# A change to a kernel

A Trainium2 kernel in Tile. Each change is traced through the code before it is run; then its result is given, and at the end why.

## The inputs

From the reference program:

~~~python
D_MODEL = 1024
BATCH = 1
SEQ = 512
DEPTH = 2
GRID_W = 64
CTX_LEN = 256
A_GROUPS = 4
A_GROUP_DIM = 128
A_WIDTH = A_GROUPS * A_GROUP_DIM
B_WIDTH = 512
CONV_WIDTH = 31
CONV_PAD = (CONV_WIDTH - 1) // 2
AB_IN = A_WIDTH + 2 * B_WIDTH
AB_MIX = A_WIDTH + B_WIDTH
C_HEADS = 4
C_KV_HEADS = 2
C_GROUP = C_HEADS // C_KV_HEADS
C_HEAD_DIM = 128
C_WIDTH = C_HEADS * C_HEAD_DIM
C_KV_WIDTH = C_KV_HEADS * C_HEAD_DIM
D_HEADS = 4
D_NOPE = 128
D_ROPE = 64
D_V = 128
Q_LORA = 384
KV_LORA = 256
D_WIDTH = D_HEADS * D_V
CD_IN = C_WIDTH + 2 * C_KV_WIDTH + Q_LORA + KV_LORA + D_ROPE
CD_SPLITS = [C_WIDTH, C_WIDTH + C_KV_WIDTH, C_WIDTH + 2 * C_KV_WIDTH,
             C_WIDTH + 2 * C_KV_WIDTH + Q_LORA, C_WIDTH + 2 * C_KV_WIDTH + Q_LORA + KV_LORA]
CD_MIX = C_WIDTH + D_WIDTH
Q_BLOCK = 128
ROPE_THETA = 10000.0
N_GROUPS = 4
EXPERTS_PER_GROUP = 8
N_EXPERTS = N_GROUPS * EXPERTS_PER_GROUP
TOP_K = 2
EXPERT_FF = 512
EXPERT_BLOCK = 128
N_MOD = 6
RMS_EPS = 1e-6
~~~

The reference program's inputs, by name, type and shape:

~~~text
x: float32 [1, 512, 1024]
c: float32 [1, 1024]
ctx: float32 [1, 256, 1024]
c_ctx: float32 [1024]
mod_w: float32 [2, 1024, 6144]
mod_b: float32 [2, 6144]
norm_mix_g: float32 [2, 1024]
norm_ffn_g: float32 [2, 1024]
w_in_ab: float32 [1, 1024, 1536]
conv_w: float32 [1, 31, 512]
conv_b: float32 [1, 512]
conv_norm_g: float32 [1, 512]
w_out_ab: float32 [1, 1024, 1024]
w_in_cd: float32 [1, 1024, 1728]
q_norm_g: float32 [1, 128]
k_norm_g: float32 [1, 128]
cq_norm_g: float32 [1, 384]
ckv_norm_g: float32 [1, 256]
w_uq: float32 [1, 384, 768]
w_ukv: float32 [1, 256, 1024]
w_out_cd: float32 [1, 1024, 1024]
router_grp_w: float32 [2, 1024, 4]
router_grp_b: float32 [2, 4]
router_exp_w: float32 [2, 1024, 32]
router_exp_b: float32 [2, 32]
exp_w_gate: float32 [2, 32, 1024, 512]
exp_w_up: float32 [2, 32, 1024, 512]
exp_w_down: float32 [2, 32, 512, 1024]
final_norm_g: float32 [1024]
~~~

## The kernel

This version passes the check below. Parts that the changes do not touch are left out, as marked.

~~~python
import math
from contextlib import ExitStack
import concourse.bass as bass
import concourse.tile as tile
from concourse import mybir
F32 = mybir.dt.float32
F32R = mybir.dt.float32r
BF = mybir.dt.bfloat16
I32 = mybir.dt.int32
AF = mybir.ActivationFunctionType
ALU = mybir.AluOpType
AX = mybir.AxisListType
PSUM = bass.MemoryType.PSUM
P = 128
D = 1024
KD = D // P
NX = 512
NC_ = 256
NT = NX + NC_
EPS = 1e-6
FF = 512
NE = 32
SEG = ((0, NX), (NX, NC_))
# ... lines 24 to 27 left out
C_TOK = 57
C_G4 = 63
C_E8 = 67
C_ODD = 75
C_BLK = 83
C_TKL = 95
C_Q0 = 55
# ... lines 35 to 40 stand in the diff
    def __getattr__(self, name):
        f = getattr(self.eng, name)
        def run(*a, **k):
            i = f(*a, **k)
            self.tc.keep_in_program_order(i)
            return i
        return run
class Kern:
    def __init__(self, ctx, tc, A, out):
        self.ctx, self.tc, self.nc, self.A, self.out = ctx, tc, tc.nc, A, out
        self.n = 0
        self.dbg = None
        self.bg = []
        self.manual = False
        self.turn, self.whole, self.fixed = 7, True, False
    def nm(self, s):
        self.n += 1
# ... lines 58 to 64 stand in the diff
        return self.psg.tile([P, 512], F32, name=self.nm("psg"), tag="psg")
    def split(self, pool, src, shape, tag, eng="v", lo_tag=None, dep=None):
        nc = self.nc
        hi = pool.tile(list(shape), F32R, name=self.nm("hi"), tag=tag)
        lo = pool.tile(list(shape), F32R, name=self.nm("lo"), tag=lo_tag or tag)
        i = nc.scalar.activation(hi, src, AF.Copy)
        if dep is not None:
            self.after(i, dep.ins.name)
        if eng == "v":
            nc.vector.tensor_tensor(lo, src, hi, op=ALU.subtract)
# ... lines 75 to 83 left out
    def mm3(self, outs, lhs, rhss, start, stop):
        T = Pinned(self.tc, self.nc.tensor) if self.fixed else self.nc.tensor
        lh, ll = lhs
        n = len(outs)
        for o, (rh, rl) in zip(outs, rhss):
            T.matmul(o, lh, rh, start=start, stop=False)
        for o, (rh, rl) in zip(outs, rhss):
            T.matmul(o, lh, rl, start=False, stop=False)
        for o, (rh, rl) in zip(outs, rhss):
            T.matmul(o, ll, rh, start=False, stop=stop)
    def setup(self):
# ... lines 95 to 102 stand in the diff
        self.XT = []
        for k in range(KD):
            t = c.tile([P, NT], F32, name=f"xt{k}")
            self.XT.append(t)
        for k in range(KD):
            nc.sync.dma_start(out=self.XT[k], in_=A["xT"][k])
        self.cols = c.tile([P, NCOL], F32, name="cols")
        nc.sync.dma_start(out=self.cols, in_=A["cols"])
# ... lines 111 to 121 left out
        self.cst = c.tile([P, NCST], F32, name="cst")
        self.ident = self.cst[:, K_ID:K_ID + P]
# ... lines 124 to 126 left out
        dp = self.ctx.enter_context(tc.tile_pool(name="dram", bufs=1, space=bass.MemoryType.DRAM))
        self.h2d = [dp.tile([NT + 1, D], F32, name="h2d0"), dp.tile([NX + 1, D], F32, name="h2d1")]
        self.yd = [dp.tile([2 * NT, D], F32, name="yd0"), dp.tile([2 * NX, D], F32, name="yd1")]
# ... lines 130 to 133 left out
        for _ in self.mod_vec_g(*a):
# ... lines 135 to 138 left out
        held, po = [], None
# ... lines 140 to 154 left out
    def mod_mm(self, po, w, k, nt, pin=False):
# ... lines 156 to 163 left out
    def mod_fin(self, po, l, v, t0, nt, dep=None):
# ... lines 165 to 175 left out
        po = self.ps(True)
# ... lines 177 to 193 left out
    def rstd_g(self, pool, tag, src, segs, dim, more=0):
# ... lines 195 to 211 left out
        for _ in range(more):
# ... lines 213 to 229 left out
        for _ in range(n):
# ... lines 231 to 236 left out
    def norm_split(self, pool, tag, r, a, sh, segs, ks=range(KD), hp=None, htag=None):
        nc = self.nc
        n = segs[-1][0] + segs[-1][1]
        H, todo = [], []
        for k in [*ks, None]:
            if k is not None:
                t = pool.tile([P, n], F32, name=self.nm("nt"), tag=tag)
                hi = (hp or pool).tile([P, n], F32R, name=self.nm("hh"), tag=htag or tag)
# ... lines 245 to 252 left out
            if k is not None:
                todo = [(lo, t, slice(o, o + w), sh[:, k, v:v + 1], hi) for v, (o, w) in enumerate(segs)]
        return H
    def add_gated(self, m, ps, o, w, g, v):
        x = self.XT[m][:, o:o + w]
        self.nc.vector.scalar_tensor_tensor(x, ps[:, :w], g[:, m, v:v + 1], x, op0=ALU.mult, op1=ALU.add)
    def out_proj(self, *a):
        for _ in self.out_proj_g(*a):
# ... lines 261 to 278 left out
    def phase_a(self):
        nc, tc, A = self.nc, self.tc, self.A
        rt = ExitStack()
        rtp = rt.enter_context(tc.tile_pool(name="rtA", bufs=8, side="right"))
        stg = rt.enter_context(tc.tile_pool(name="stgA", bufs=4, side="right"))
        wsp = rt.enter_context(tc.tile_pool(name="wspA", bufs=6, side="right"))
        with ExitStack() as es:
            E = es.enter_context
# ... lines 287 to 293 left out
            H = []
# ... lines 295 to 382 left out
            pa = []
# ... lines 384 to 386 left out
                    x = act.tile([P, NT], F32, name=self.nm("pa"), tag="a3")
# ... lines 388 to 392 left out
            CX, CC = [], []
            for t in range(4):
                CX.append(rtp.tile([P, 516], F32, name=self.nm("tx"), tag="rt"))
                nc.sync.dma_start(out=CX[t], in_=A["dftx"][t])
            for t in range(2):
                CC.append(act.tile([P, 512], F32, name=self.nm("tc"), tag="a3"))
                nc.sync.dma_start(out=CC[t], in_=A["dftt"][t])
            Y, U = [], []
# ... lines 401 to 414 left out
            mid = [self.ps(True) for _ in range(2)]
            for po, ts, n, tab in ((mid[0], range(4), 258, CX), (mid[1], range(4, 6), 256, CC)):
                fourier([(po[32 * g:32 * g + 1], 0, g, slice(64, 65)) for g in range(4)], ts, n, tab)
            half = slice(0, 64), slice(64, P)
# ... lines 419 to 444 left out
            og = self.out_proj_g(stg, wsp, "w_out", range(4), Y, SEG, self.mod[0, 2], 0)
# ... lines 446 to 458 left out
            src = cv
# ... lines 460 to 494 left out
    def phase_c(self, pss):
        self.turn = 2
        nc, tc, A = self.nc, self.tc, self.A
        V, S, T = nc.vector, nc.scalar, nc.tensor
        rt = ExitStack()
        rtp = rt.enter_context(tc.tile_pool(name="rtC", bufs=8, side="right"))
        stg = rt.enter_context(tc.tile_pool(name="stgC", bufs=3, side="right"))
        wsp = rt.enter_context(tc.tile_pool(name="wspC", bufs=6, side="right"))
        with ExitStack() as es:
            E = es.enter_context
            pool = lambda n, b: E(tc.tile_pool(name=n, bufs=b, reuse_waits="tile"))
# ... lines 506 to 511 left out
                raw = stg.tile([P, n], F32, name=self.nm("wc"), tag="stg")
# ... lines 513 to 516 left out
            ahead = {i: wload("w_cd", i * D, (KD, P), self.squared) for i in order[:1]}
# ... lines 518 to 528 left out
            H = self.norm_split(a3, "a3", r, a1, self.mod[1, 0], SEG)
# ... lines 530 to 604 left out
            def trans_unit(u):
# ... lines 606 to 611 left out
                for b in range(2):
                    po = self.ps()
                    for j in range(3):
                        kt = 3 * b + j
# ... lines 616 to 620 left out
            def value_unit(u):
                hv, out, qh = u["half"], u["out"], u["qt"] // 2
                if qh == 0:
                    op, ot = u["pool"]
# ... lines 625 to 634 left out
            def units(q, k, vs, vc, scale, out, pool, **rope):
                us, half = [], None
                for qt in range(4):
                    if qt % 2 == 0:
                        half = {}
# ... lines 640 to 715 left out
            def mla_qr(hp):
# ... lines 717 to 720 left out
                for i in range(2):
                    own, other = slice(64 * i, 64 * i + 64), slice(64 - 64 * i, 128 - 64 * i)
# ... lines 723 to 781 left out
    def moe(self, l, segs, outp, rt, last=False):
        self.turn = 7 - l
        nc, tc, A = self.nc, self.tc, self.A
        V, S, T, G = nc.vector, nc.scalar, nc.tensor, nc.gpsimd
        n = segs[-1][0] + segs[-1][1]
        nt = n // P
        nv = len(segs)
        sh2, gate = self.mod[l, 3], self.mod[l, 5]
        h2d, yd = self.h2d[l], self.yd[l]
        vt = lambda t_: 0 if t_ < NX // P else 1
        with ExitStack() as es:
            E = es.enter_context
            ring = E(tc.tile_pool(name=f"ring{l}", bufs=7, reuse_waits="tile"))
            wp = E(tc.tile_pool(name=f"moep{l}", bufs=1, reuse_waits="tile"))
            shared = [None]
            def slot(w=4096, dt=F32):
                return ring.tile([P, w], dt, name=self.nm("ring"), tag="ring")
            def keep(shape, dt=F32, tag=None, bufs=1, q=0):
                nm = self.nm("mk")
                if tag is None:
                    return wp.tile([P] + list(shape), dt, name=nm, tag=nm)
                if shared[0] is not None:
                    if (tag, q) not in shared[0]:
                        shared[0][tag, q] = wk.tile([P] + list(shape), dt, name=nm, tag=tag, bufs=bufs)
                    return shared[0][tag, q]
                return wk.tile([P] + list(shape), dt, name=nm, tag=tag, bufs=bufs)
# ... lines 808 to 817 left out
            hs = slot()
            off = [0]
            sm = lambda *shape: carve(hs, off, *shape)
            a2 = self.mod_scale(l, 4, C_FFNG)
            zb = keep([256], BF)
            V.memset(zb, 0.0)
            iota = keep([P], BF)
            V.tensor_copy(iota, self.cst[:, K_IOTA:K_IOTA + P])
            nc.sync.dma_start(out=h2d[0:1, :].rearrange("o (p c) -> (o p) c", c=P), in_=zb[0:8].bitcast(F32))
            for a in range(2 * nt):
                nc.sync.dma_start(out=yd[P * a:P * a + P, :].rearrange("p (b c) -> p b c", c=P),
                                  in_=zb.bitcast(F32)[:, None, :].to_broadcast([P, KD, P]))
            rw, rb = sm(KD, 36), sm(36)
            nc.sync.dma_start(out=hs[:, 0:36 * (KD + 1)], in_=A["rw"][l])
            bck = lambda ap, w: ap[:, :, None].to_broadcast([P, KD, w])
            idb = self.ident[:, None, :].to_broadcast([P, KD, P])
            cb = sm(nv, 36)
            sm0 = off[0]
            ssum, sqb, qv = sm(n), sm(n), sm(nv, 36)
            rwa, rws = [], []
            for v in range(nv):
                rwa.append(sm(KD, 36))
            sm1 = off[0]
            for v in range(nv):
                rws.append(sm(KD, 36))
                V.tensor_tensor(rwa[v], rw, bck(a2[:, :, v], 36), op=ALU.mult)
                V.tensor_tensor(rws[v], rw, bck(sh2[:, :, v], 36), op=ALU.mult)
            da, dsh = [None] * nv, [None] * nv
            def diag(X, dst, col):
                X.tensor_tensor(dst, idb, bck(col, P), op=ALU.mult)
            def logit_shift():
                pcb = self.ps()
                for v in range(nv):
                    q = qv[:, v, :]
                    V.tensor_reduce(q, rws[v].rearrange("p k e -> p e k"), axis=AX.X, op=ALU.add)
                    V.tensor_tensor(q, q, rb, op=ALU.add)
                    T.matmul(pcb[:, 36 * v:36 * v + 36], self.ones, q, start=True, stop=True)
                V.tensor_copy(cb.rearrange("p v c -> p (v c)"), pcb[:, :36 * nv])
                off[0] = sm1
# ... lines 857 to 873 stand in the diff
                    next(lg_, None)
            pG = self.ps(True)
            T.matmul(pG[:, :37 * nt], zb[:, 0:P], zb[:, :37 * nt], start=True, stop=False)
            G3 = pG[:, :37 * nt].rearrange("p (t c) -> p t c", c=37)
            def stats(k):
                for t_ in range(nt):
                    T.matmul(G3[:, t_, 0:36], self.XT[k][:, P * t_:P * t_ + P], rwa[vt(t_)][:, k, :], start=False, stop=False)
                if k == 0:
                    S.activation(ssum, self.XT[k][:, :n], AF.Square)
# ... lines 883 to 887 left out
            for _ in outp():
                if m:
                    stats(m - 1)
                m += 1
                if m == 3:
                    load(6 if nv == 2 else 5)
                    logit_shift()
# ... lines 895 to 907 stand in the diff
                G.memset(xs, 0.0)
                G.memset(xg, 0.0)
            stats(KD - 1)
            if nv == 2:
                load(1)
            self.exp_set()
            shr = [keep([D], tag="xt", bufs=2) for _ in range(nv if nv == 2 else 0)]
            def shift_rows(v, hh):
                po = self.ps()
                T.matmul(po, self.ones, dsh[v][:, 4 * hh:4 * hh + 4, :].rearrange("p k c -> p (k c)"), start=True, stop=True)
# ... lines 918 to 924 stand in the diff
                    for q in range(4):
                        k = 4 * hh + q
                        if nv == 1:
                            T.transpose(po[:, P * q:P * q + P], self.XT[k][:, P * t_:P * t_ + P], self.ident)
                        else:
                            T.matmul(po[:, P * q:P * q + P], self.XT[k][:, P * t_:P * t_ + P], da[vt(t_)][:, k, :], start=True, stop=True)
                    pos_.append(po)
                tms[t_] = (tm, pos_, [])
            def evac(t_, hh, X):
                tm, pos_, done = tms[t_]
                cs_ = slice(512 * hh, 512 * hh + 512)
# ... lines 936 to 1002 left out
            og = sm(nt, 4)
# ... lines 1004 to 1025 left out
            RH = keep([2, nt, 192], BF)
# ... lines 1027 to 1076 left out
            for q in range(2):
                x = keep([nt, P], BF, tag="Sx", bufs=2)
                for t_ in range(nt):
                    V.tensor_scalar(x[:, t_, :], iota, pos[:, nt * q + t_:nt * q + t_ + 1], None, op0=ALU.is_equal)
                oh.append(x)
            V.tensor_tensor(rs, rk, ck, op=ALU.subtract)
            def placed(c):
                po = self.ps()
                for q in range(2):
                    for t_ in range(nt):
                        T.matmul(po[:, :c.stop - c.start], oh[q][:, t_, :], RH[:, q, t_, c], start=t_ == 0 and q == 0, stop=t_ == nt - 1 and q == 1)
                return po
# ... lines 1089 to 1102 stand in the diff
                eng[0] = nc.sync
            G.memset(RH[:, 0, :, 160:192], 0.0)
            G.tensor_scalar(RH[:, 1, :, 160:192], O[:, 1], float(n), None, op0=ALU.mult)
            ge = sm(nt, 4)
            V.tensor_tensor(ge, Gl, bc(gm, 4), op=ALU.subtract)
            S.activation(ge, ge, AF.Exp)
            ex = sm(nt)
            V.tensor_tensor(ex, m2, m1, op=ALU.subtract)
            S.activation(ex, ex, AF.Exp)
            gs = sm(nt)
# ... lines 1113 to 1126 left out
            pb = placed(slice(64, 192))
            tb = keep([32])
            V.tensor_reduce(tb, third(pb[:, 0:96]), axis=AX.X, op=ALU.add)
            def out_rows(dst, ids, choice):
                x = sm(ids.shape[-1])
                V.tensor_scalar(x, ids, 0.0, 8192.0, op0=ALU.is_lt, op1=ALU.mult)
                V.tensor_tensor(x, x, ids, op=ALU.add)
                V.tensor_tensor(dst, x, choice, op=ALU.add)
# ... lines 1135 to 1140 stand in the diff
                    pw = self.ps()
                    T.matmul(pw[:, :32], self.cst[:, K_PRM + P * q:K_PRM + P * q + P], tb, start=True, stop=True)
                    V.tensor_copy(wd[:, q], pw[:, :32])
            cnt = keep([32])
            V.tensor_copy(cnt, pc[:, :32])
            nbf = keep([4, 32])
            ov = keep([32])
            V.tensor_tensor(ov, cnt, capf, op=ALU.subtract)
            bm = keep([32, 12], tag="S")
            V.tensor_tensor(bm, ov[:, :, None].to_broadcast([P, 32, 12]), ccol(C_BLK, 12, 32), op=ALU.is_gt)
            V.tensor_reduce(nbf[:, 0], bm, axis=AX.X, op=ALU.add)
            V.tensor_tensor(nbf[:, 1], cnt, capf, op=ALU.min)
            V.tensor_scalar(nbf[:, 1], nbf[:, 1], 64.0, None, op0=ALU.is_gt)
            two = lambda q: nbf[:, q].rearrange("p (a b) -> p a b", b=2)
# ... lines 1155 to 1161 stand in the diff
            V, S, T, G = nc.vector, nc.scalar, Pinned(tc, nc.tensor), nc.gpsimd
            self.whole = False
            rsk = rs.rearrange("p (k t) -> p k t", k=2)
            def spill_ids(cur, c):
                pq = self.ps()
                for q in range(2):
                    d = rsk[:, q]
                    if cur is not None:
                        d = keep([nt], tag="rd")
                        V.tensor_scalar(d, rsk[:, q], cur, None, op0=ALU.subtract)
                    x = keep([nt, P], BF, tag="Sx", bufs=2)
                    V.tensor_tensor(x, self.cst[:, K_I64:K_I64 + P][:, None, :].to_broadcast([P, nt, P]), bc(d, P), op=ALU.is_equal)
                    for t_ in range(nt):
                        r_ = RH[:, q, t_, :][:, c]
                        T.matmul(pq[:, :r_.shape[-1]], x[:, t_, :], r_, start=q == 0 and t_ == 0, stop=q == 1 and t_ == nt - 1)
                return pq
            def spill_cols(f, i, pq, w):
                V.tensor_reduce(f[:, 0], pq[:, 0:2 * w].rearrange("p (h e) -> p e h", h=2), axis=AX.X, op=ALU.add)
                V.tensor_copy(i[:, 0], f[:, 0])
                V.tensor_scalar(f[:, 0], f[:, 0], -1.0, None, op0=ALU.add)
                V.tensor_reduce(f[:, 1], third(pq[:, 2 * w:5 * w]), axis=AX.X, op=ALU.add)
                V.tensor_scalar(f[:, 2], f[:, 0], 0.0, 8192.0, op0=ALU.is_lt, op1=ALU.mult)
                V.tensor_tensor(f[:, 2], f[:, 2], f[:, 0], op=ALU.add)
                V.tensor_tensor(i[:, 1], f[:, 2], pq[:, 5 * w:6 * w], op=ALU.add)
# ... lines 1186 to 1195 stand in the diff
                xt = keep([KD, np_], tag=tag, bufs=bufs)
                for hh in range(2):
                    po = self.ps()
                    for q in range(4):
                        k = 4 * hh + q
                        T.transpose(po[:, np_ * q:np_ * q + np_], src[rows, P * k:P * k + P], self.ident[rows, rows])
                    dst = xt[:, 4 * hh:4 * hh + 4, :]
                    sv = po[:, :4 * np_].rearrange("p (q c) -> p q c", q=4)
                    if nv == 1:
                        for q in range(4):
                            k = 4 * hh + q
                            if hh:
                                V.tensor_scalar(xt[:, k, :], po[:, np_ * q:np_ * q + np_], a2[:, k, 0:1], sh2[:, k, 0:1], op0=ALU.mult, op1=ALU.add)
                            else:
                                S.activation(xt[:, k, :], po[:, np_ * q:np_ * q + np_], AF.Identity, bias=sh2[:, k, 0:1], scale=a2[:, k, 0:1])
                    elif hh:
                        V.tensor_copy(dst, sv)
# ... lines 1213 to 1248 stand in the diff
                    d, p = dst[64 * i:64 * i + 64, 512 * dh:512 * dh + 512], pd[64 * dh:64 * dh + 64, :]
                    if add:
                        V.tensor_tensor(d, p, d, op=ALU.add)
                    else:
                        S.activation(d, p, AF.Copy)
            def combine(ms, yh, yl, sel):
                for m in ms:
                    pss = [self.ps() for _ in segs]
                    for z, y in enumerate((yh, yl)):
                        for p, (o, w) in zip(pss, segs):
                            T.matmul(p[:, :w], y(m), sel(m)[:, o:o + w], start=z == 0, stop=z == 1)
                    for v, (p, (o, w)) in enumerate(zip(pss, segs)):
                        self.add_gated(m, p, o, w, gate, v)
            def spill_gather(e, ids):
                G.indirect_dma_start(
                    out=xs[half(e % 2)], out_offset=None, in_=h2d,
                    in_offset=bass.IndirectOffsetOnAxis(ap=ids[0:64], axis=0),
                    bounds_check=n, oob_is_err=False)
            def spill_sel(so, h, idc):
                V.tensor_scalar(so[h], self.cst[h, K_IOTA:K_IOTA + n], idc[h], None, op0=ALU.is_equal)
# ... lines 1269 to 1275 stand in the diff
                    S.activation(ys[half(e % 2), cs_], p, AF.Copy)
                scatter(ys[half(e % 2)], rows[0:64])
            def spill_split(e, parts, yh, yl):
                for cs_, p in parts:
                    S.activation(yh[half(e % 2), cs_], p, AF.Copy)
                for cs_, p in parts:
                    V.tensor_tensor(yl[half(e % 2), cs_], p, yh[half(e % 2), cs_], op=ALU.subtract)
            def clear(i, *ts):
                for t in ts:
                    G.memset(t[half(i)].bitcast(F32), 0.0)
            def spill_combine(h, so, yh, yl):
                combine(range(KD), lambda m: yh[h, P * m:P * m + P], lambda m: yl[h, P * m:P * m + P], lambda m: so[h, :])
            def scatter(y, rows):
                G.indirect_dma_start(
                    out=yd, out_offset=bass.IndirectOffsetOnAxis(ap=rows, axis=0), in_=y, in_offset=None,
                    bounds_check=2 * n - 1, oob_is_err=False)
            def spill_rest(e, W, blocks, ys, direct):
# ... lines 1293 to 1295 left out
                with tc.For_i(0, blocks, 1):
                    V.tensor_scalar(cur, cur, 64.0, None, op0=ALU.add)
                    pq = spill_ids(cur, slice(e, 192, 32))
                    io, ii = keep([3, 1], tag="rio"), keep([2, 1], I32, tag="rii")
                    spill_cols(io, ii, pq, 1)
                    spill_gather(e, ii[:, 0])
                    if not direct:
                        spill_sel(so, half(e % 2), io[:, 0])
                    parts = spill_block(W, e, io[:, 1])
                    if direct:
                        spill_store(e, parts, ys[0], ii[:, 1])
# ... lines 1307 to 1318 stand in the diff
                for p, (o, w) in zip(pss, segs):
                    T.matmul(p[:, :w], self.ones, self.eps.to_broadcast([P, w]), start=True, stop=False)
# ... lines 1321 to 1335 stand in the diff
                V.tensor_tensor(sqs[7], sqs[7], sqs[6], op=ALU.add)
                total(1)
                total(3)
                total(5)
                total(7, True)
                if not last:
                    po = self.ps(True)
                    for k in range(KD):
                        self.mod_mm(po, early[k], k, KD, pin=True)
                    self.held = po
                return pss
            def finish(r):
# ... lines 1348 to 1351 left out
                rb = self.rstd_fin(ring, "ring", r, segs, D)
                for m in range(KD):
                    o = res[m]
                    if m in (3, 6):
                        G.tensor_tensor(o, o, rb, op=ALU.mult)
                    else:
                        V.scalar_tensor_tensor(o, self.XT[m][:, :n], self.cols[:, C_FING + m:C_FING + m + 1], rb, op0=ALU.mult, op1=ALU.mult)
                    nc.sync.dma_start(out=self.out[m], in_=o)
            half = lambda i: slice(64 * i, 64 * i + 64)
# ... lines 1361 to 1377 stand in the diff
                        for i in range(2):
                            e = 2 * pr_ + i
                            spill_gather(e, si[:, 0, e:e + 1])
                            if not direct:
                                clear(i, *ys)
                                spill_sel(so, half(i), sf[:, 0, e:e + 1])
                        for i in range(2):
                            e = 2 * pr_ + i
                            with tc.If(rs_[i] > 0):
                                parts = spill_block(Ws[i], e, sf[:, 1, e:e + 1])
                                if direct:
                                    spill_store(e, parts, ys[0], si[:, 1, e:e + 1])
                                else:
                                    spill_split(e, parts, *ys)
                        if not direct:
                            spill_combine(slice(0, P), so, *ys)
                        for i in range(2):
# ... lines 1395 to 1466 stand in the diff
                finish(r)
            self.whole = True
            return r
def layout(i):
    import numpy as np
    f = lambda a: np.ascontiguousarray(np.asarray(a))
    kp = lambda w: np.asarray(w).reshape(KD, P, -1)
    A = {}
# ... lines 1475 to 1482 left out
    cols = np.zeros((P, NCOL), np.float32)
# ... lines 1484 to 1497 left out
    cst = np.zeros((P, NCST), np.float32)
# ... lines 1499 to 1512 left out
    W = np.asarray(i["w_in_cd"])[0]
# ... lines 1514 to 1547 left out
    gu = np.concatenate([g, u], 6)
    turn = np.arange(NE).reshape(4, 4, 2).transpose(1, 0, 2).reshape(NE)
# ... lines 1550 to 1584 left out
    A = {n: nc.dram_tensor(n, a.shape, mybir.dt.from_np(a.dtype), kind="ExternalInput").ap() for n, a in arrays.items()}
# ... lines 1586 to 1591 left out
~~~

## The check

Each version is built for the chip and then run in the instruction-level simulator with its race detector on. The run must end, and the outputs must be finite and agree with the reference within bounds. A version can fail by a data race, a semaphore race, a deadlock, NaN or inf, wrong values, a read of memory that it has not written, or a refusal by the build. The simulator fills memory that was never written with NaN and refuses most reads of bytes that still belong to an earlier tile. Tile gives a tile its slot at its first write; tiles of one tag take their slots in the order in which the code first writes them, while other ready work may be reordered; a deadlock over slots is found when the kernel is built.

## Change 1, to the kernel above

~~~diff
--- before.py
+++ after.py
@@ -35,6 +35,7 @@
 NCOL = 101
 K_ID, K_IOTA, K_TRI, K_PRM, K_I64 = 0, 128, 896, 1024, 1280
 NCST = 1408
+ORDER = (0, 2, 1, 3, 4, 6, 5, 8, 7, 9, 12, 13, 10, 11, 14, 15)
 class Pinned:
     def __init__(self, tc, eng):
         self.tc, self.eng = tc, eng
@@ -58,7 +59,7 @@
         return f"{s}_{self.n}"
     def ps(self, hold=False):
         self.turn += not hold
-        if self.whole and not hold and self.turn % 8 == 0:
+        if self.whole and not hold and self.turn % 4 == 0:
             return self.bank()
         return self.psum.tile([P, 512], F32, name=self.nm("ps"), tag="ps")
     def bank(self):
@@ -95,8 +96,8 @@
         nc, tc, A = self.nc, self.tc, self.A
         E = self.ctx.enter_context
         self.const = E(tc.tile_pool(name="const", bufs=1))
-        self.psum = E(tc.tile_pool(name="psum", bufs=7, space=PSUM))
-        self.psg = E(tc.tile_pool(name="psg", bufs=1, space=PSUM))
+        self.psum = E(tc.tile_pool(name="psum", bufs=6, space=PSUM))
+        self.psg = E(tc.tile_pool(name="psg", bufs=2, space=PSUM))
         c = self.const
         self.cc = c.tile([P, KD, 2], F32, name="cc")
         nc.sync.dma_start(out=self.cc, in_=A["cc"])
@@ -857,17 +858,21 @@
                 if nv == 2:
                     da[0] = sm(KD, P)
                     diag(G, da[0], a2[:, :, 0])
-            lq, spare = [], []
+            lq, spare, taken = [], [], []
             eng = [nc.sync]
             pin = tc.keep_in_program_order
             def load_parts():
-                for e in range(0, NE, 2):
-                    for src in (A["gu"][l, e, 0], A["gu"][l, e, 1], A["gu"][l, e + 1, 0], A["gu"][l, e + 1, 1], A["dn"][l, e], A["dn"][l, e + 1]):
-                        a = slot() if len(lq) % 8 != 6 else spare[0].tile([P, 4096], F32, name=self.nm("ring"), tag="ring")
-                        for c in ((slice(0, 2048), slice(2048, 4096)) if len(lq) >= 3 * NE - 3 else (slice(0, 4096),)):
-                            pin(eng[0].dma_start(out=a[:, c], in_=src[:, c]))
-                        lq.append(a)
-                        yield
+                gu = lambda p, i, h: A["gu"][l, 2 * ORDER[p] + i, h]
+                dn = lambda p, i: A["dn"][l, 2 * ORDER[p] + i]
+                todo = [gu(0, 0, 0)]
+                for p in range(16):
+                    todo += [gu(p, 0, 1), gu(p, 1, 0), dn(p, 0), gu(p, 1, 1), dn(p, 1)] + ([gu(p + 1, 0, 0)] if p < 15 else [])
+                for src in todo:
+                    a = slot() if len(lq) % 8 != 6 or taken else spare[0].tile([P, 4096], F32, name=self.nm("ring"), tag="ring")
+                    for c in ((slice(0, 2048), slice(2048, 4096)) if len(lq) >= 3 * NE - 3 else (slice(0, 4096),)):
+                        pin(eng[0].dma_start(out=a[:, c], in_=src[:, c]))
+                    lq.append(a)
+                    yield
             lg_ = load_parts()
             def load(k):
                 for _ in range(k):
@@ -895,13 +900,13 @@
             rt.close()
             spare.append(E(tc.tile_pool(name=f"ringx{l}", bufs=1, reuse_waits="tile")))
             wk = E(tc.tile_pool(name=f"moew{l}", bufs=1, reuse_waits="tile"))
-            xg = wk.tile([P, D], F32, name="xg", tag="xg")
+            xg = wk.tile([P, D], F32, name="xg")
             xs = wk.tile([P, D], F32, name="xs")
-            hb = wk.tile([P, D], F32, name="hb")
+            hb = wk.tile([P, 2, 2, P], F32, name="hb")
             k3 = lambda t: t.rearrange("p (k c) -> p k c", k=KD)
             V, S, T, G = (Pinned(tc, e) for e in (nc.vector, nc.scalar, nc.tensor, nc.gpsimd))
             if nv == 2:
-                da[1], dsh[0], dsh[1] = (k3(t) for t in (xg, xs, hb))
+                da[1], dsh[0], dsh[1] = (k3(t) for t in (xg, xs, keep([D], tag="y3", bufs=3)))
                 for t, c in ((dsh[0], sh2[:, :, 0]), (dsh[1], sh2[:, :, 1]), (da[1], a2[:, :, 1])):
                     diag(G, t, c)
             else:
@@ -918,7 +923,7 @@
                 return lambda: S.activation(shr[v][:, 512 * hh:512 * hh + 512], po, AF.Copy)
             tms = {}
             def token_major(t_):
-                tm = hb if t_ % 3 == 2 else keep([D], tag="y3", bufs=2)
+                tm = keep([D], tag="y3", bufs=3)
                 pos_ = []
                 for hh in range(2):
                     po = self.ps()
@@ -1089,14 +1094,16 @@
             pb = placed(slice(0, 64))
             idf, idi = keep([16]), keep([16], I32)
             V.tensor_reduce(idf, pb[:, 0:64].rearrange("p (h a b) -> p a h b", h=2, b=2), axis=AX.XY, op=ALU.add)
-            V.tensor_copy(idi, idf)
+            pad = sm(16)
+            V.tensor_scalar(pad, idf, 0.5, 8192.0, op0=ALU.is_lt, op1=ALU.mult)
+            V.tensor_tensor(idi, pad, idf, op=ALU.add)
             V.tensor_scalar(idf, idf, -1.0, None, op0=ALU.add)
             def gather(pr_):
                 return G.indirect_dma_start(
                     out=xg, out_offset=None, in_=h2d,
                     in_offset=bass.IndirectOffsetOnAxis(ap=idi[:, pr_:pr_ + 1], axis=0),
                     bounds_check=n, oob_is_err=False)
-            gather(0)
+            gather(ORDER[0])
             if nv == 1:
                 eng[0] = G
                 load(2)
@@ -1135,6 +1142,13 @@
             chc, yrow = keep([16]), keep([16], I32)
             V.tensor_reduce(chc, pb[:, 96:128].rearrange("p (a b) -> p a b", b=2), axis=AX.X, op=ALU.add)
             out_rows(yrow, idf, chc)
+            back, bf = keep([2, nt], I32), [sm(nt), sm(nt)]
+            V.tensor_tensor(bf[0], og[:, :, 0], og[:, :, 1], op=ALU.add)
+            V.tensor_scalar(bf[0], bf[0], -8192.0, 8191.0, op0=ALU.mult, op1=ALU.add)
+            V.tensor_tensor(bf[1], self.cols[:, C_TOK:C_TOK + nt], self.cols[:, C_TKL:C_TKL + nt], op=ALU.add)
+            V.tensor_tensor(bf[0], bf[0], bf[1], op=ALU.add)
+            V.tensor_copy(back[:, 0], bf[0])
+            V.tensor_scalar(back[:, 1], bf[0], float(n), None, op0=ALU.add)
             wd = keep([2, 32])
             def slot_weights():
                 for q in range(2):
@@ -1155,7 +1169,8 @@
             V.tensor_reduce(nbf[:, 3, 0:16], two(0), axis=AX.X, op=ALU.add)
             V.tensor_reduce(nbf[:, 2, 0:16], two(1), axis=AX.X, op=ALU.add)
             V.tensor_tensor(nbf[:, 2, 0:16], nbf[:, 2, 0:16], nbf[:, 3, 0:16], op=ALU.add)
-            V.tensor_copy(nbf[:, 2:4, 16:32], nbf[:, 2:4, 0:16])
+            for p, r_ in enumerate(ORDER):
+                G.tensor_copy(nbf[:, 2:4, 16 + p:17 + p], nbf[:, 2:4, r_:r_ + 1])
             nbi = keep([4, 32], I32)
             V.tensor_copy(nbi, nbf)
             G.memset(hs[:, 0:1], 0.0)
@@ -1186,10 +1201,9 @@
             sf, si = keep([3, 32]), keep([2, 32], I32)
             def spill_table():
                 spill_cols(sf, si, spill_ids(None, slice(0, 192)), 32)
-            def weights(e):
-                b, i = 6 * (e // 2), e % 2
-                return ([g.rearrange("p (k c f) -> p k c f", k=4, c=2) for g in lq[b + 2 * i:b + 2 * i + 2]],
-                        lq[b + 4 + i].rearrange("p (k d) -> p k d", k=4))
+            def weights(p):
+                return [(lambda h, i=i: lq[6 * p + 2 * i + h * (1 + i)].rearrange("p (k c f) -> p k c f", k=4, c=2),
+                         lambda i=i: lq[6 * p + 3 + 2 * i].rearrange("p (k d) -> p k d", k=4)) for i in range(2)]
             spills = []
             def xpose(src, rows, tag, bufs):
                 np_ = rows.stop - rows.start
@@ -1213,36 +1227,32 @@
                     else:
                         S.activation(dst, sv, AF.Copy)
                 return xt
-            def gate_up(W, xt, s, wcol, mid=None, bank=None, tag=""):
-                po = (bank or self.ps)()
-                for k in range(KD):
-                    if mid and k == KD // 2:
-                        mid()
+            def gate_up(po, W, xt, s, ks):
+                for k in ks:
                     for c in range(2):
-                        T.matmul(po[64 * c:64 * c + 64, :], xt[:, k, s], W[0][k // 4][:, k % 4, c, :], start=k == 0, stop=k == KD - 1)
-                sg = keep([256], tag="sg")
-                S.activation(sg, po[:, :256], AF.Silu)
-                h = [hb[:, P * b:P * b + P] for b in ((6, 7) if tag else (0, 1))]
+                        T.matmul(po[64 * c:64 * c + 64, :], xt[:, k, s], W[0](k // 4)[:, k % 4, c, :], start=k == 0, stop=k == KD - 1)
+            def gated(po, wcol):
+                h = hb[:, 0]
+                S.activation(h.rearrange("p b c -> p (b c)"), po[:, :256], AF.Silu)
                 for b in range(2):
-                    cs_ = slice(P * b, P * b + P)
-                    V.scalar_tensor_tensor(h[b], sg[:, cs_], wcol, po[:, 256 + P * b:384 + P * b], op0=ALU.mult, op1=ALU.mult)
+                    V.scalar_tensor_tensor(h[:, b], h[:, b], wcol, po[:, 256 + P * b:384 + P * b], op0=ALU.mult, op1=ALU.mult)
                 return h
-            def turned(h, tag=""):
-                ht = []
+            def turned(h):
                 for b in range(2):
                     po = self.ps()
-                    T.transpose(po[:, :P], h[b], self.ident)
-                    ht.append(keep([P], tag=f"ot{b}") if tag == "o" else hb[:, P * (2 + 2 * int(tag) + b):P * (3 + 2 * int(tag) + b)])
-                    S.activation(ht[b], po[:, :P], AF.Copy)
-                return ht
-            def down(W, ht, mid=None):
+                    T.transpose(po[:, :P], h[:, b], self.ident)
+                    S.activation(hb[:, 1, b], po[:, :P], AF.Copy)
+                return [hb[:, 1, b] for b in range(2)]
+            def extra(W, xt, s, wcol):
+                po = self.ps()
+                gate_up(po, W, xt, s, range(KD))
+                return down(W, turned(gated(po, wcol)))
+            def down(W, ht):
                 pd = self.ps()
                 for j, kt in enumerate((0, 2, 1, 3)):
-                    if mid and j == 2:
-                        mid()
                     for dh in range(2):
                         T.matmul(pd[64 * dh:64 * dh + 64, :], ht[kt % 2][:, 64 * (kt // 2):64 * (kt // 2) + 64],
-                                 W[1][:, kt, 512 * dh:512 * dh + 512], start=j == 0, stop=j == 3)
+                                 W[1]()[:, kt, 512 * dh:512 * dh + 512], start=j == 0, stop=j == 3)
                 return pd
             def place(dst, i, pd, add=True):
                 for dh in range(2):
@@ -1269,7 +1279,7 @@
             def spill_block(W, e, wc):
                 i = e % 2
                 xt = xpose(xs, half(i), "xto", 1)
-                pd = down(W, turned(gate_up(W, xt, slice(0, 64), wc, tag="o"), "o"))
+                pd = extra(W, xt, slice(0, 64), wc)
                 return [(slice(512 * dh, 512 * dh + 512), pd[64 * dh:64 * dh + 64, :]) for dh in range(2)]
             def spill_store(e, parts, ys, rows):
                 for cs_, p in parts:
@@ -1307,12 +1317,6 @@
                     else:
                         spill_split(e, parts, *ys)
                         spill_combine(half(e % 2), so, *ys)
-            def fetched(m):
-                pss_ = [self.ps() for _ in segs]
-                for t_ in range(nt):
-                    o = P * t_ - segs[vt(t_)][0]
-                    T.matmul(pss_[vt(t_)][:, o:o + P], fy[t_][:, P * m:P * m + P], self.ident, start=o == 0, stop=False)
-                return pss_
             def token_rstd():
                 sqs = [t[:, n * q:n * q + n] for t in (slot(), slot()) for q in range(4)]
                 pss = [self.bank()] + [self.ps(True) for _ in segs[1:]]
@@ -1321,15 +1325,8 @@
                 def total(k, stop=False):
                     for p, (o, w) in zip(pss, segs):
                         T.matmul(p[:, :w], self.ones, sqs[k][:, o:o + w], start=False, stop=stop)
-                yh, yl, sel = pend
-                ahead = fetched(0)
                 for m in range(KD):
-                    pss_, ahead = ahead, fetched(m + 1) if m + 1 < KD else None
-                    for z, y in enumerate((yh, yl)):
-                        for p, (o, w) in zip(pss_, segs):
-                            T.matmul(p[:, :w], y(m), sel(m)[:, o:o + w], start=False, stop=z == 1)
-                    for v, (p, (o, w)) in enumerate(zip(pss_, segs)):
-                        self.add_gated(m, p, o, w, gate, v)
+                    combine([m], *pend)
                     self.squared = S.activation(sqs[m], self.XT[m][:, :n], AF.Square)
                     if m in (1, 3, 5):
                         G.tensor_tensor(sqs[m], sqs[m], sqs[m - 1], op=ALU.add)
@@ -1361,17 +1358,16 @@
             def value(q, e, hi):
                 kw = dict(min_val=0, max_val=hi) if hi else {}
                 return nc.values_load(nbi[0:1, q, e:e + 1], **kw)
-            def overflow(pr_, Ws, xt, y, ys, direct):
+            def overflow(pos_, pr_, Ws, xt, y, ys, direct):
                 shared[0] = {}
-                if pr_ % 8 == 0:
-                    spills[:] = nc.values_load_multi_w_load_instructions(nbi[0:1, 2, pr_:pr_ + 8])[1]
-                with tc.If(spills[pr_ % 8] > 0, label=f"ov{l}_{pr_}"):
+                if pos_ % 8 == 0:
+                    spills[:] = nc.values_load_multi_w_load_instructions(nbi[0:1, 2, 16 + pos_:24 + pos_])[1]
+                with tc.If(spills[pos_ % 8] > 0, label=f"ov{l}_{pr_}"):
                     tc.mark_branch_hint_location(f"sp{l}_{pr_}", "LikelyTaken", [mybir.EngineType.PE])
                     for i in range(2):
                         e = 2 * pr_ + i
                         with tc.If(value(1, e, None) > 0):
-                            h = gate_up(Ws[i], xt, half(1 - i), wd[:, 1 - i, e:e + 1], tag="o")
-                            place(y, 1 - i, down(Ws[i], turned(h, "o")), False)
+                            place(y, 1 - i, extra(Ws[i], xt, half(1 - i), wd[:, 1 - i, e:e + 1]), i == 1)
                     with tc.If(value(3, pr_, None) > 0, label=f"sp{l}_{pr_}"):
                         rs_ = [value(0, 2 * pr_ + i, 12) for i in range(2)]
                         so = None if direct else keep([n], F32R, tag="S")
@@ -1395,72 +1391,105 @@
                             with tc.If(rs_[i] > 1):
                                 spill_rest(2 * pr_ + i, Ws[i], rs_[i] - 1, ys, direct)
                 shared[0] = None
-            xts = {0: xpose(xg, slice(0, P), "xt", 2)}
-            gather(1)
+            def read_back(t_):
+                v = stage[0][:, 2048 * (t_ % 2):2048 * (t_ % 2) + 2048].rearrange("p (q c) -> p q c", q=2)
+                for q in range(2):
+                    G.memset(v[:, q], 0.0)
+                    G.indirect_dma_start(
+                        out=v[:, q], out_offset=None, in_=yd,
+                        in_offset=bass.IndirectOffsetOnAxis(ap=back[:, q, t_:t_ + 1], axis=0),
+                        bounds_check=2 * n - 1, oob_is_err=False)
+            def merge(t_):
+                v = stage[0][:, 2048 * (t_ % 2):2048 * (t_ % 2) + 2048].rearrange("p (q c) -> p q c", q=2)
+                V.tensor_tensor(v[:, 0], v[:, 0], v[:, 1], op=ALU.add)
+                for hh in range(2):
+                    po = self.ps()
+                    for q in range(4):
+                        T.transpose(po[:, P * q:P * q + P], v[:, 0, P * (4 * hh + q):P * (4 * hh + q) + P], self.ident)
+                    for q in range(4):
+                        k = 4 * hh + q
+                        x = self.XT[k][:, P * t_:P * t_ + P]
+                        V.scalar_tensor_tensor(x, po[:, P * q:P * q + P], gate[:, k, vt(t_):vt(t_) + 1], x, op0=ALU.mult, op1=ALU.add)
+                if t_ + 2 < nt:
+                    read_back(t_ + 2)
+            mc = lambda m: slice(P * m, P * m + P)
+            xt = xpose(xg, slice(0, P), "xt", 2)
+            gather(ORDER[1])
             load(1)
-            fy = []
-            def fetch_rows(j):
-                a = slot()
-                v = a.rearrange("p (t q c) -> p t q c", t=2, q=2)
-                for t_ in range(2):
+            pend, stage = None, []
+            pa = self.bank()
+            gate_up(pa, weights(0)[0], xt, half(0), range(4))
+            slot_weights()
+            for p, r_ in enumerate(ORDER):
+                direct = r_ % 4 < 2
+                y = keep([D], tag="y3", bufs=3)
+                ys = [xs] if direct else [keep([D], F32R, tag="y3", bufs=3) for _ in range(2)]
+                G.memset(y[64:128], 0.0)
+                W = weights(p)
+                tc.mark_branch_hint_location(f"ov{l}_{r_}", "LikelyTaken", [mybir.EngineType.PE])
+                if p == 12:
+                    stage.append(spare[0].tile([P, 4096], F32, name=self.nm("ring"), tag="ring"))
+                    for t_ in range(2):
+                        read_back(t_)
+                gate_up(pa, W[0], xt, half(0), range(4, KD))
+                h = gated(pa, wd[:, 0, 2 * r_:2 * r_ + 1])
+                if p > 12 and 2 * (p - 13) < nt:
+                    merge(2 * (p - 13))
+                other = self.bank()
+                gate_up(other, W[1], xt, half(1), range(2))
+                ht = turned(h)
+                if p == 0:
+                    spill_table()
+                if pend:
+                    combine(range(4), *pend)
+                gate_up(other, W[1], xt, half(1), range(2, 4))
+                if pend:
+                    combine(range(4, KD), *pend)
+                place(y, 0, down(W[0], ht), False)
+                overflow(p, r_, W, xt, y, ys, direct)
+                load(4)
+                if p == 15 and not last:
+                    early = []
                     for q in range(2):
-                        o = n * q + P * (2 * j + t_)
-                        pin(nc.sync.dma_start(out=v[:, t_, q], in_=yd[o:o + P, :]))
-                    V.tensor_tensor(v[:, t_, 0], v[:, t_, 0], v[:, t_, 1], op=ALU.add)
-                    fy.append(v[:, t_, 0])
-            for pr_ in range(16):
-                direct = pr_ < 15
-                y = keep([D], tag="y3", bufs=2)
-                ys = [xs] if direct else [keep([D], F32R, tag="y3", bufs=2), keep([D], F32R, tag="xg")]
-                G.memset(y, 0.0)
-                if pr_:
+                        a = slot()
+                        for j in range(2):
+                            pin(nc.sync.dma_start(out=a[:, 2048 * j:2048 * j + 2048].rearrange("p (k n) -> p k n", k=2), in_=A["modw"][1, 2, 2 * q + j]))
+                        early += [a[:, D * k:D * k + D] for k in range(4)]
+                gate_up(other, W[1], xt, half(1), range(4, 6))
+                own = xt
+                if p < 15:
+                    xt = xpose(xg, slice(0, P), "xt", 2)
+                    if p < 14:
+                        gather(ORDER[p + 2])
+                gate_up(other, W[1], own, half(1), range(6, KD))
+                if p == 11:
+                    taken.append(1)
+                else:
                     load(1)
-                W = [weights(2 * pr_ + i) for i in range(2)]
-                wcol = lambda i: wd[:, i, 2 * pr_ + i:2 * pr_ + i + 1]
-                ht = [None] * 2
-                def turn(i, h, also=None):
-                    def run():
-                        ht[i] = turned(h, str(i))
-                        if also:
-                            also()
-                    return run
-                h = gate_up(W[0], xts[pr_], half(0), wcol(0), None if pr_ else slot_weights, self.bank)
-                tc.mark_branch_hint_location(f"ov{l}_{pr_}", "LikelyTaken", [mybir.EngineType.PE])
-                h = gate_up(W[1], xts[pr_], half(1), wcol(1), turn(0, h, None if pr_ else spill_table))
-                if not direct:
-                    for j in range(2):
-                        fetch_rows(j)
-                overflow(pr_, W, xts[pr_], y, ys, direct)
-                load(4)
-                if not direct:
-                    if nt > 4:
-                        fetch_rows(2)
-                    if not last:
-                        early = []
-                        for q in range(2):
-                            a = slot()
-                            for j in range(2):
-                                pin(nc.sync.dma_start(out=a[:, 2048 * j:2048 * j + 2048].rearrange("p (k n) -> p k n", k=2), in_=A["modw"][1, 2, 2 * q + j]))
-                            early += [a[:, D * k:D * k + D] for k in range(4)]
-                pd = down(W[0], ht[0], turn(1, h))
+                h = gated(other, wd[:, 1, 2 * r_ + 1:2 * r_ + 2])
+                if p > 12 and 2 * (p - 13) + 1 < nt:
+                    merge(2 * (p - 13) + 1)
+                if p < 15:
+                    pa = self.bank()
+                    nw = weights(p + 1)[0]
+                    gate_up(pa, nw, xt, half(0), range(2))
+                ht = turned(h)
+                if p < 15:
+                    gate_up(pa, nw, xt, half(0), range(2, 4))
+                place(y, 1, down(W[1], ht))
                 load(1)
-                if pr_ + 1 < 16:
-                    xts[pr_ + 1] = xpose(xg, slice(0, P), "xt", 2)
-                    if pr_ + 2 < 16:
-                        gather(pr_ + 2)
-                place(y, 0, pd)
-                place(y, 1, down(W[1], ht[1]))
                 if direct:
-                    scatter(y, yrow[:, pr_:pr_ + 1])
-            yh, yl = ys
-            for q in range(2):
-                cs_ = slice(512 * q, 512 * q + 512)
-                S.activation(yh[:, cs_], y[:, cs_], AF.Copy)
-                V.tensor_tensor(yl[:, cs_], y[:, cs_], yh[:, cs_], op=ALU.subtract)
-            sel = keep([n], F32R, tag="S")
-            V.tensor_scalar(sel, self.cst[:, K_IOTA:K_IOTA + n], idf[:, 15:16], None, op0=ALU.is_equal)
-            mc = lambda m: slice(P * m, P * m + P)
-            pend = (lambda m: yh[:, mc(m)], lambda m: yl[:, mc(m)], lambda m: sel)
+                    scatter(y, yrow[:, r_:r_ + 1])
+                    pend = None
+                    continue
+                yh, yl = ys
+                for q in range(2):
+                    cs_ = slice(512 * q, 512 * q + 512)
+                    S.activation(yh[:, cs_], y[:, cs_], AF.Copy)
+                    V.tensor_tensor(yl[:, cs_], y[:, cs_], yh[:, cs_], op=ALU.subtract)
+                sel = keep([n], F32R, tag="S")
+                V.tensor_scalar(sel, self.cst[:, K_IOTA:K_IOTA + n], idf[:, r_:r_ + 1], None, op0=ALU.is_equal)
+                pend = ((lambda m, a=yh: a[:, mc(m)]), (lambda m, a=yl: a[:, mc(m)]), (lambda m, a=sel: a))
             self.exp_set()
             r = token_rstd()
             if last:
~~~

### Trace

1. Hunks in order.
- ORDER: a visiting order for the 16 pairs.
- `ps`: every 4th turn goes to `psg`. Pools become psum 6 and psg 2.
- `load_parts`: new order in `lq`, plus a `taken` flag for the spare slot.
- `xg` loses its tag, `hb` shrinks to [P,2,2,P], `dsh[1]` moves to tag y3 with bufs=3.
- `token_major` always uses y3.
- `idi` gains a pad, and the first gather follows ORDER.
- New `back` table. `nbf` columns 16:32 are permuted.
- `weights`, `gate_up`, `gated`, `turned`, `extra`, `down` are rewritten.
- `fetched` is removed and `token_rstd` calls `combine`.
- `overflow` is indexed by position.
- `read_back` and `merge` are new, and the pair loop is rewritten.

2. ORDER holds each of 0 to 15 once. `todo` per p is g00, g01, g10, d0, g11, d1, which is 96 entries. `weights(p)`: i=0 gives gu at 6p and 6p+1, dn at 6p+3; i=1 gives gu at 6p+2 and 6p+2+2=6p+4, dn at 6p+5. The index match is exact.

3. Is each weight loaded before use, and does each slot free in time? For l=0 the visible calls are load(6), load(1), load(1), so 8 precede the loop; for l=1 5+2+1=8.
- Trip 0 reads lq[0..5] and prefetches lq[6]. load(4) comes after `overflow` and takes the slots of lq[0..3], that is g00, g01, g10 and d0. Outside `overflow`, which can read them again, g10 was finished by `range(2, 4)` and d0 by `down(W[0], ht)`. The following matmuls, `range(4, 6)`, use half 1, lq[4]. The next load(1) follows `range(6, KD)`, and the last follows `down(W[1], ht)`.
- Middle trip 11: 74 loaded, load(4) reaches 78. lq[78] would be the spare one (78%8=6). The single load is replaced by `taken.append(1)`, and the last load puts lq[78] in the ring. The ring then holds 71..77, seven tiles; the slot of lq[71]=6*11+5, d1 of trip 11, has just been read by `down`.
- Trip 12: 79 loaded, reads 72..77 and prefetches 78. Trip 14 starts with 91 and reaches 96. Trip 15 reads 90..95. `early` takes the slots of 89 and 90, both finished. No trip asks for a tile not yet appended.

4. `stage` at trip 12 takes the spare slot of lq[70]=6*11+4, whose last read is `range(6, KD)` in trip 11. Free.

5. Are y3's three slots enough? Let the slots be a, b, c.
- Trip 0, direct: y=a.
- Trip 1 (r=2, not direct): y=b, yh=c, yl=a after the scatter of trip 0.
- Trip 2: y=b, after the split of trip 1 read it; `combine(..., *pend)` in trip 2 then reads c and a.
- Trip 3: y=c, yh=a, yl=b.
- Trips 12 to 15 repeat y, yh, yl. The new yh and yl are first written in `clear` or at the end of the trip, both after the two `combine` calls.

`sel` and `so` share "S": sel of p is used by the combines of p+1 before `overflow` writes `so`, and sel of p+1 comes after. No wait points forward.

6. `dsh[1]` in y3: tokens 0 and 1 take the other two slots, and token 2 takes the slot of `dsh[1]`. That is where token 2 earlier overwrote `hb`, which was then `dsh[1]`, so the needed order against `shift_rows(1, .)` is unchanged. The lines calling it are left out.

7. `hb`: `gated` writes hb[:,0] and `turned` hb[:,1]. `down(W[0], ht)` is issued before `overflow`, whose `extra` reuses both; the second `gated` and `turned` come after. Tile's tracking orders these reuses.

8. Is `y` fully written? `G.memset(y[64:128], 0.0)` covers the upper half, `place(y, 0, ..., False)` the lower. In overflow, i=0 copies into half 1 (replacing zeros), and i=1 adds into half 0. The last `place` adds to half 1. All parts are kept.

9. PSUM groups: `pa` and `other` each own a bank. Each has two groups on partitions 0-63 and 64-127, different quadrants, which the Trainium skill's PSUM page calls independent. `other` stays open across `overflow`, which draws from `psum` because `self.whole` is False. k=0 sets start, k=7 sets stop, and the ranges 0-1, 2-3, 4-5, 6-7 cover all of k once. The next `pa` reuses the bank read by `gated(pa)`.

10. Empty slots: `pad` is 8192 where idf<0.5, taken before the minus one, so the gather skips them (bounds n) and stale xg remains. Is it finite? For nv=2 xg was filled by `diag(G, da[1])`; for nv=1 by `G.memset(xg, 0.0)`. Weight columns from one-hot sums are zero there, and sel compares with -1, so nothing is added. Scatter ids of -1 become 8191, out of bounds.

11. Direct is r%4<2. In `layout`, `turn` reshapes (group, 4, 2) and swaps the first two axes, so pair r belongs to group r%4. Direct pairs are 0, 1, 4, 5, 8, 9, 12, 13, visited at positions 0, 2, 4, 6, 7, 9, 10, 11. All scatters precede `read_back` at 12, on one DRAM tile that Tile tracks.
`back` is -1+TOK+TKL where og[0]+og[1]=1, else at least 8191, skipped over memset zeros. Second choices add n, as `O*float(n)` does. That TOK+TKL is id+1 fits the sum over h and the later minus one; the lines filling it are left out. The other groups reach XT by `combine`. No token is added twice.

12. `merge`: trips 13, 14, 15 give tokens 0 to 5; nt=4 ends at trip 14. `read_back(t_ + 2)` reuses the same half of `stage` after its transposes. `merge` reads one PSUM and one SBUF tensor, legal for VectorE. Apart from the in-place additions of `combine` and `merge` themselves, the later readers of XT inside `moe` are `token_rstd` and `finish`, so early additions disturb no printed reader. The last pend is combined in `token_rstd`.

13. `nbf[:, 2:4, 16:32]`: 16 single columns from ORDER fill it before `nbi` copies it. `overflow` reads 16+pos at positions 0 and 8, while `value(3, pr_)` stays by pair. Hint labels use r_ on both sides.

14. Space: y3 +4096, hb -2048, sg -1024, ot0 and ot1 -1024, back +48. That is about +48 bytes before padding, with the total not printed. `pad` and `bf` add at most 28 words to the carve of `hs`, whose fill at that point is left out.

15. PSUM slots outside the pair loop: 6 plus 2 banks is 8. Holds come only from `psum`, so with `mid` (2) and another hold, 3 psum banks remain and 3 of 4 turns go there. `token_rstd` holds one bank plus two psum banks into phase C, where turn 4 then takes the other psg slot. Whether any unseen line keeps more alive cannot be read; no printed code does.

16. Forecast: no fault was found in the printed lines. The riskiest new access is the `stage` tile in the spare slot, closed by `taken.append(1)` replacing the load of lq[78]. What remains is PSUM pressure in the left-out phases and the unseen carve. A pass is expected.

Verdict before the run: it passes the check (chance of passing: 73 in 100).

### Result

The version passed the check. It also gave the right result on a Trainium2 chip.

## Why change 1 passed

A near version deadlocked:

~~~text
DeadlockException: Deadlock detected!
Tile ring_482_3460 (needed by I-3461, InstDMACopy from kernel.py::870) is waiting for a slot of tag 'ring' of pool 'ring0' (bufs=7); all of that tag's slots are held by ring_335_2319, ring_336_2321, ring_337_2323, ring_338_2325, ring_339_2327, ring_340_2329, ring_418_2904.
Tile ps_430_3016 (needed by I-3006, BassTileConditionalBlock from kernel.py::1362) is waiting for a slot of tag 'ps' of pool 'psum' (bufs=7); only 1 of that tag's slots is held (by ps_419_2906), but this control-flow block can't start until as many are free as its body uses.
[cut]
~~~

From that version to this one:

~~~diff
--- before.py
+++ after.py
@@ -60,5 +60,5 @@
     def ps(self, hold=False):
         self.turn += not hold
-        if self.whole and not hold and self.turn % 8 == 0:
+        if self.whole and not hold and self.turn % 4 == 0:
             return self.bank()
         return self.psum.tile([P, 512], F32, name=self.nm("ps"), tag="ps")
@@ -97,6 +97,6 @@
         E = self.ctx.enter_context
         self.const = E(tc.tile_pool(name="const", bufs=1))
-        self.psum = E(tc.tile_pool(name="psum", bufs=7, space=PSUM))
-        self.psg = E(tc.tile_pool(name="psg", bufs=1, space=PSUM))
+        self.psum = E(tc.tile_pool(name="psum", bufs=6, space=PSUM))
+        self.psg = E(tc.tile_pool(name="psg", bufs=2, space=PSUM))
         c = self.const
         self.cc = c.tile([P, KD, 2], F32, name="cc")
@@ -826,4 +826,7 @@
             V.tensor_copy(iota, self.cst[:, K_IOTA:K_IOTA + P])
             nc.sync.dma_start(out=h2d[0:1, :].rearrange("o (p c) -> (o p) c", c=P), in_=zb[0:8].bitcast(F32))
+            for a in range(2 * nt):
+                nc.sync.dma_start(out=yd[P * a:P * a + P, :].rearrange("p (b c) -> p b c", c=P),
+                                  in_=zb.bitcast(F32)[:, None, :].to_broadcast([P, KD, P]))
             rw, rb = sm(KD, 36), sm(36)
             nc.sync.dma_start(out=hs[:, 0:36 * (KD + 1)], in_=A["rw"][l])
@@ -1168,5 +1171,5 @@
             V.tensor_tensor(nbf[:, 2, 0:16], nbf[:, 2, 0:16], nbf[:, 3, 0:16], op=ALU.add)
             for p, r_ in enumerate(ORDER):
-                G.tensor_copy(nbf[0:1, 2:4, 16 + p:17 + p], nbf[0:1, 2:4, r_:r_ + 1])
+                G.tensor_copy(nbf[:, 2:4, 16 + p:17 + p], nbf[:, 2:4, r_:r_ + 1])
             nbi = keep([4, 32], I32)
             V.tensor_copy(nbi, nbf)
@@ -1415,5 +1418,4 @@
             load(1)
             pend, stage = None, []
-            other = self.ps(True)
             pa = self.bank()
             gate_up(pa, weights(0)[0], xt, half(0), range(4))
@@ -1434,4 +1436,5 @@
                 if p > 12 and 2 * (p - 13) < nt:
                     merge(2 * (p - 13))
+                other = self.bank()
                 gate_up(other, W[1], xt, half(1), range(2))
                 ht = turned(h)
~~~

The easiest place to break was the conditional block in `overflow`, which runs while the half-built sum in `other` is still live.

In the near version `other = self.ps(True)` came once before the loop, so one of tag 'ps''s seven slots stayed taken through every trip. The message states the rule: the block cannot start until as many slots are free as its body uses. One held, by ps_419, left six, so by the message the body wanted all seven. ps_419 is numbered just after ring_418, the load before that line, and no other tile is named between the two, so it is `other`. Its later matmuls, `range(4, 6)` and `range(6, KD)`, come after the block, and the later trips use the same tile again, so its slot could not come free first. The ring wait is downstream: ring_482 needs the slot of a weight tile, and the `load(4)` follows the block.

Here `other = self.bank()` inside the loop puts the sum in `psg`, now `bufs=2` beside `pa`. With `self.whole = False` the block's `self.ps()` calls never draw on `psg`. `place(y, 0, down(W[0], ht), False)` has read the last earlier 'ps' tile, so all six `psum` slots can come free. That six suffice is shown by the build.

The trace in hindsight. Step 9 decided it: "`other` stays open across `overflow`, which draws from `psum` because `self.whole` is False." It reached the right separation but not the rule in the message, that the block waits for all the slots its body uses; step 15 counts slots only outside the pair loop, so nothing counted them at the block. Recounts hold: 74 loads at trip 11, ring 71..77, net 48 bytes. Steps 6, 11, 14 and 15 lean on left-out lines (`shift_rows` calls, the TOK and TKL columns, the carve, holds in other phases); the pass settles those doubts for this version. The trace named no fault.

To carry over. When a PSUM accumulation is kept open across a Tile conditional block, check that its tile is not of the tag the block's body allocates from, or that beside it as many of that tag's slots can be free as the body uses: by the message, the block waits until they are.
